# A change to a kernel

A Trainium2 kernel in Tile. Each change is traced through the code before it is run; then its result is given, and at the end why.

## The inputs

From the reference program:

~~~python
D_MODEL = 1024
BATCH = 1
SEQ = 1024
DEPTH = 2
N_MIXERS = 2
HEAD_DIM_A = 64
DIL_GROUPS = ((128, 1), (512, 4), (2048, 16))
HEADS_PER_GROUP_A = 6
N_HEADS_A = HEADS_PER_GROUP_A * len(DIL_GROUPS)
WIDTH_A = N_HEADS_A * HEAD_DIM_A
N_BUCKETS = 32
T5_MAX_DISTANCE = 1024
N_HEADS_B = 16
QK_NOPE_DIM = 64
QK_ROPE_DIM = 32
V_HEAD_DIM = 64
Q_LORA_RANK = 256
KV_LORA_RANK = 128
WIDTH_B = N_HEADS_B * V_HEAD_DIM
IN_B = Q_LORA_RANK + KV_LORA_RANK + QK_ROPE_DIM + WIDTH_B
ROPE_THETA = 10000.0
Q_BLOCK = 128
DEPTH_A = (DEPTH + N_MIXERS - 1) // N_MIXERS
DEPTH_B = DEPTH // N_MIXERS
DEEPNORM_ALPHA = (2.0 * DEPTH) ** 0.25
DEEPNORM_BETA = (8.0 * DEPTH) ** -0.25
LN_EPS = 1e-5
RMS_EPS = 1e-6
NEG_INF = -1e30
kernel_name = "hybrid_dilated_mla_encoder"
_drawn_inputs = setup_inputs
def setup_inputs(seed: int = 0) -> dict:
    key = jax.random.key(seed)
    ks = jax.random.split(key, 20)
    nrm = jax.random.normal
    D = D_MODEL
    x = nrm(ks[0], (BATCH, SEQ, D), jnp.float32)
    c = nrm(ks[1], (BATCH, D), jnp.float32)
    rel_bias = 0.2 * nrm(ks[2], (N_BUCKETS, N_HEADS_A), jnp.float32)
    ada_w = 0.5 * D ** -0.5 * nrm(ks[3], (DEPTH, D, 3 * D), jnp.float32)
    ada_b = 0.02 * nrm(ks[4], (DEPTH, 3 * D), jnp.float32)
    ln_g = 1.0 + 0.05 * nrm(ks[5], (DEPTH, D), jnp.float32)
    ln_b = 0.02 * nrm(ks[6], (DEPTH, D), jnp.float32)
    a_w_in = D ** -0.5 * nrm(ks[7], (DEPTH_A, D, 4 * WIDTH_A), jnp.float32)
    a_w_in = a_w_in.at[:, :, 2 * WIDTH_A:3 * WIDTH_A].multiply(DEEPNORM_BETA)
    a_w_out = DEEPNORM_BETA * WIDTH_A ** -0.5 * nrm(ks[8], (DEPTH_A, WIDTH_A, D), jnp.float32)
    b_w_in = D ** -0.5 * nrm(ks[9], (DEPTH_B, D, IN_B), jnp.float32)
    b_q_norm = 1.0 + 0.05 * nrm(ks[10], (DEPTH_B, Q_LORA_RANK), jnp.float32)
    b_w_uq = Q_LORA_RANK ** -0.5 * nrm(ks[11], (DEPTH_B, Q_LORA_RANK, N_HEADS_B * (QK_NOPE_DIM + QK_ROPE_DIM)), jnp.float32)
    b_kv_norm = 1.0 + 0.05 * nrm(ks[12], (DEPTH_B, KV_LORA_RANK), jnp.float32)
    b_w_ukv = KV_LORA_RANK ** -0.5 * nrm(ks[13], (DEPTH_B, KV_LORA_RANK, N_HEADS_B, QK_NOPE_DIM + V_HEAD_DIM), jnp.float32)
    b_w_ukv = b_w_ukv.at[..., QK_NOPE_DIM:].multiply(DEEPNORM_BETA).reshape(
        DEPTH_B, KV_LORA_RANK, N_HEADS_B * (QK_NOPE_DIM + V_HEAD_DIM))
    b_w_out = DEEPNORM_BETA * WIDTH_B ** -0.5 * nrm(ks[14], (DEPTH_B, WIDTH_B, D), jnp.float32)
    return {"x": x, "c": c, "rel_bias": rel_bias, "ada_w": ada_w, "ada_b": ada_b,
            "ln_g": ln_g, "ln_b": ln_b, "a_w_in": a_w_in, "a_w_out": a_w_out,
            "b_w_in": b_w_in, "b_q_norm": b_q_norm, "b_w_uq": b_w_uq, "b_kv_norm": b_kv_norm,
            "b_w_ukv": b_w_ukv, "b_w_out": b_w_out}
def setup_inputs(seed=0):
    import zlib
    import numpy as np
    out = dict(_drawn_inputs(seed))
    spreads = {}
    factors = {'c': 4.708,
     'rel_bias': 8.0,
     'ada_w': 4.559,
     'ada_b': 8.0,
     'a_w_in': 8.0,
     'a_w_out': 8.0,
     'b_w_in': 5.026,
     'b_q_norm': 8.0,
     'b_w_uq': 8.0,
     'b_kv_norm': 8.0,
     'b_w_ukv': 3.494,
     'b_w_out': 5.159}
    for name, (base, spread) in spreads.items():
        noise = np.random.default_rng([zlib.crc32(name.encode()), seed]).standard_normal(out[name].shape)
        drawn = base * np.exp(spread * noise) if base else spread * noise
        out[name] = __import__('jax').numpy.asarray(drawn.astype(out[name].dtype))
    for name, factor in factors.items():
        out[name] = (out[name] * factor).astype(out[name].dtype)
    return out
~~~

## The kernel

This version passes the check below. Parts that the changes do not touch are left out, as marked.

~~~python
import itertools
import math
import numpy as np
import concourse.bass as bass
import concourse.tile as tile
from concourse import mybir
F32 = mybir.dt.float32
F32R = mybir.dt.float32r
AF = mybir.ActivationFunctionType
ALU = mybir.AluOpType
AX = mybir.AxisListType
PSUM = bass.MemoryType.PSUM
DRAM = bass.MemoryType.DRAM
P = 128
S = 1024
D = 1024
NK = D // P
NPAIR_A = 9
NPAIR_B = 8
ALPHA = math.sqrt(2.0)
NEG = -1e30
MAX_F = 3.0e38
SHARE = ((6, 2), (4, 2), (4, 2)) + ((5, 0),) * 5
AHEAD = 1.08
HALVES = (slice(0, 512), slice(512, 1024))
LAST = (slice(0, 512), slice(512, 768), slice(768, 1024))
FIXED = {mybir.EngineType.PE, mybir.EngineType.SP}
def f32(ap):
    return ap.bitcast(F32)
def weave(*gens):
    live = [[g, 0.0, float(total)] for g, total in gens]
    while live:
        it = min(live, key=lambda e: e[1] / e[2])
        try:
            it[1] += next(it[0])
        except StopIteration:
            live.remove(it)
def steps(gen, n):
    for _ in itertools.islice(gen, n):
        yield 1.0
def chain(*gens):
    for g in gens:
        yield from g
class Trunk:
    def __init__(self, nc, tc, A, out):
        self.nc, self.tc, self.A, self.out = nc, tc, A, out
        self.n = 0
        self.bias = {}
    def nm(self, s):
        self.n += 1
        return f"{s}_{self.n}"
    def gt(self, dt=F32, name="g", shape=(P, 1024)):
        return self.G.tile(list(shape), dt, tag="g", name=self.nm(name))
    def ht(self, dt=F32, name="h", shape=(P, 1024)):
        return self.H.tile(list(shape), dt, tag="h", name=self.nm(name))
    def bank(self, name="b"):
        return self.PS.tile([P, 512], F32, tag="b", name=self.nm(name))
    def mm3(self, out, wh, wl, xh, xl, start, stop):
        mm = self.nc.tensor.matmul
        mm(out, wh, xh, start=start, stop=False)
        mm(out, wh, xl, start=False, stop=False)
        mm(out, wl, xh, start=False, stop=stop)
    def w_load(self, src, width=1024):
        t = self.gt(F32, "wraw")
        self.nc.sync.dma_start(t[:, :width], src)
        return t
    def w_split(self, raw, width=1024, lo_engine=None):
        h, l = self.gt(F32R, "wh"), self.gt(F32R, "wl")
        self.nc.scalar.activation(h[:, :width], raw[:, :width], AF.Copy)
        (lo_engine or self.nc.gpsimd).tensor_tensor(l[:, :width], raw[:, :width], f32(h[:, :width]), op=ALU.subtract)
        return h, l
    def run(self):
        nc, tc, A = self.nc, self.tc, self.A
        with tc.tile_pool(name="C", bufs=1) as self.C, tc.tile_pool(name="G", bufs=33) as self.G, tc.tile_pool(
            name="DR", bufs=1, space=DRAM
        ) as self.DR:
            self.PS_cm = tc.tile_pool(name="PS", bufs=8, space=PSUM)
            self.PS = self.PS_cm.__enter__()
            self.PB_cm = tc.tile_pool(name="PB", bufs=1, space=PSUM)
            with tc.tile_pool(name="KP", bufs=1) as self.KP:
# ... lines 81 to 85 left out
            with tc.manual_schedule(engines=FIXED):
                with tc.tile_pool(name="M", bufs=1) as self.M, tc.tile_pool(name="H", bufs=14) as self.H, tc.tile_pool(
# ... lines 88 to 97 left out
    def consts(self):
        nc, A = self.nc, self.A
        C = self.C
        self.ident = C.tile([P, P], F32, name="ident")
        nc.sync.dma_start(self.ident, A["ident"])
        self.ones = C.tile([P, 1], F32, name="ones")
        nc.gpsimd.memset(self.ones, 1.0)
        self.ones_r = C.tile([P, P], F32R, name="ones_r")
        self.eps = C.tile([P, 2], F32, name="eps")
        nc.gpsimd.memset(self.eps[:, 0:1], 1e-5)
        nc.gpsimd.memset(self.eps[:, 1:2], 1e-6)
        self.sc = C.tile([P, NK], F32, name="sc")
        self.bcol = C.tile([P, NK, 2], F32, name="bcol")
        self.mcol = C.tile([P, NK, 2], F32, name="mcol")
        self.bcol1 = C.tile([P, 4, NK], F32, name="bcol1")
        self.mcol1 = C.tile([P, 2, NK], F32, name="mcol1")
        self.stat = [C.tile([P, 2, 6, 8], F32, name=f"stat{g}") for g in range(3)]
        self.sel = C.tile([P, 3, P], F32R, name="sel")
    def startup(self):
        nc, A, KP = self.nc, self.A, self.KP
# ... lines 118 to 126 left out
        def load_d(dd):
            adas[dd] = [self.gt(F32, "ada") for _ in range(2)]
            for j in range(2):
                sync.dma_start(adas[dd][j], A["ada_ss0"][dd, :, j * 1024 : (j + 1) * 1024])
            xcs[dd] = self.gt(F32, "xc")
            sync.dma_start(xcs[dd], A["xt"][dd])
# ... lines 133 to 142 left out
        def mod_acc(dd):
            a = KP.tile([P, 256], F32, tag="ot", bufs=3, name=self.nm("acc"))
# ... lines 145 to 162 left out
        def mod_col(dd):
            parts = accs.pop(dd)
            pm = self.bank("pm")
            pm = [pm[:, 0:1], (pm[:, 1:2] if len(parts) == 1 else self.bank("pm")[:, 0:1])]
            for i, (w, x) in enumerate(parts):
                for j in range(2):
                    nc.tensor.matmul(pm[j], w[:, j * P : j * P + P], x, start=i == 0, stop=i == len(parts) - 1)
            for j in range(2):
                nc.scalar.activation(self.mcol[:, dd, j : j + 1], pm[j], AF.Identity, bias=self.bcol[:, dd, j : j + 1])
        def u_hi(dd):
            self.uh[dd], self.ul[dd] = self.gt(F32R, "uh"), self.gt(F32R, "ul")
            x, shift, scale = xcs[dd], self.mcol[:, dd, 0:1], self.mcol[:, dd, 1:2]
            for sl in [slice(0, 1024)] if dd else [slice(0, 512), slice(512, 1024)]:
                nc.scalar.activation(self.uh[dd][:, sl], x[:, sl], AF.Identity, bias=shift, scale=scale)
                if dd:
                    nc.scalar.activation(x[:, sl], x[:, sl], AF.Identity, bias=shift, scale=scale)
                else:
                    nc.vector.tensor_scalar(x[:, sl], x[:, sl], scale, shift, op0=ALU.mult, op1=ALU.add)
                    u_lo(dd, sl)
        def u_lo(dd, sl=slice(0, 1024)):
            nc.vector.tensor_tensor(self.ul[dd][:, sl], xcs[dd][:, sl], f32(self.uh[dd][:, sl]), op=ALU.subtract)
        def in_block(dd, blocks=(0, 1, 2)):
            for b in blocks:
# ... lines 186 to 188 left out
                if dd:
                    pairs = [pairs[0], pairs[2], pairs[1]]
                for n, (w, u) in enumerate(pairs):
                    for hf in range(2):
                        nc.tensor.matmul(
                            acc_psum[b][hf], w[:, ks], u[:, hf * 512 : hf * 512 + 512],
                            start=dd == 0 and n == 0, stop=dd == NK - 1 and n == 2,
                        )
        mod_acc(0)
        nc.vector.tensor_scalar(self.bcol[:, :, 1], self.bcol[:, :, 1], 1.0, None, op0=ALU.add)
        whl.append(self.w_split(raws[0]))
        mod_col(0)
        u_hi(0)
        whl.append(self.w_split(raws[1], lo_engine=nc.vector))
        in_block(0, (0, 1))
        mod_acc(1)
        whl.append(self.w_split(raws[2], lo_engine=nc.vector))
        for dd in range(1, NK):
            if dd + 1 < NK:
# ... lines 208 to 231 left out
    def bias_load(self):
        nc, A = self.nc, self.A
        rb = self.rb
        rr = rb[0:32, 0:96].rearrange("a (g h) -> a g h", g=3)[:, :, 0:6]
        nc.sync.dma_start(rr, A["rel_bias"].rearrange("a (g h) -> a g h", g=3))
        oh = self.KP.tile([33, 3 * 512], F32, tag="vt", bufs=1, name="oh")
        nc.sync.dma_start(oh, A["onehot"])
        selr = self.gt(F32, "selr", (P, 3 * P))
        nc.sync.dma_start(selr, A["sel"])
        self.bias_in = rb, oh, selr
    def bias_split(self):
        nc = self.nc
        selr = self.bias_in[2]
        nc.scalar.activation(self.sel.rearrange("a b c -> a (b c)"), selr, AF.Copy)
        self.lines = self.gt(F32, "lines", (96, 512))
        self.lines_d = [self.DR.tile([6, 512], F32, name=f"lines_d{g}") for g in range(3)]
    def bias_line(self, g):
        nc = self.nc
        rb, oh = self.bias_in[:2]
        pl = self.bank("pl")
        nc.tensor.matmul(pl, rb, oh[:, g * 512 : g * 512 + 512], start=True, stop=True)
        rows = slice(32 * g, 32 * g + 6)
        nc.scalar.copy(self.lines[rows, :], pl[rows, :])
    def bias_write(self, g):
        (self.nc.scalar if g else self.nc.sync).dma_start(self.lines_d[g], self.lines[32 * g : 32 * g + 6, :])
    def bias_tile(self, head):
# ... lines 258 to 261 left out
        bt = self.KP.tile([P, 3, 256], F32, tag="bias", bufs=2, name=self.nm("bias"))
        if g == 0:
            for v in range(3):
                nc.sync.dma_start(bt[:, v, :], bass.AP(ld.tensor, base + 1 + 64, [[1, P], [1, 256]]))
            nc.gpsimd.memset(bt[:, 0, 192:256], NEG)
            nc.gpsimd.memset(bt[:, 2, 0:64], NEG)
        elif g == 1:
            for v in range(2):
                nc.sync.dma_start(bt[:, v, :], bass.AP(ld.tensor, base + 1 + 128 * v, [[1, P], [1, 256]]))
        else:
            nc.sync.dma_start(bt[:, 0, 0:128], bass.AP(ld.tensor, base + 129, [[1, P], [1, P]]))
        self.bias[head] = bt
    def a_prefetch(self, b):
        if self.a_next <= b and self.a_next < self.A["wa"].shape[0]:
            self.a_queue[self.a_next] = self.w_load(self.A["wa"][self.a_next])
            self.a_next += 1
    def a_dest(self, p):
        g = p // 3
        d = {}
        if g < 2:
            d["qh"], d["ql"] = [self.gt(F32R, "qh") for _ in range(2)], self.gt(F32R, "ql")
            d["k"] = [self.KP.tile([P, 1152], F32R, tag=f"k{e}", bufs=2, name=self.nm("k")) for e in range(2)]
            d["vT"] = self.KP.tile([P, 1152], F32, tag="vT", bufs=1, name=self.nm("vT"))
# ... lines 285 to 288 left out
        else:
            d["q"] = self.gt(F32, "q2")
            d["k"] = self.KP.tile([P, 1152], F32, tag="k0", bufs=2, name=self.nm("k2"))
            d["vT"] = self.KP.tile([P, 1152], F32, tag="vT", bufs=1, name=self.nm("vT2"))
        return d
    def a_view(self, t, g, hf, pad):
        if g == 0:
            return t[:, pad + hf * 512 : pad + hf * 512 + 512]
        if g == 1:
            return t[:, 0:1024].rearrange("p (r j) -> p j r", r=4)[:, hf * 128 : hf * 128 + 128, :]
        return t[:, 0:1024].rearrange("p (i j) -> p j i", i=8)[:, hf * 64 : hf * 64 + 64, :]
    def a_evac(self, kind, p, d, hf, ps):
        nc = self.nc
        g = p // 3
        src = ps if g == 0 else ps.rearrange("p (j r) -> p j r", r=4 if g == 1 else 8)
        if kind == "v":
            nc.scalar.copy(self.a_view(d["vT"], g, hf, 64), src)
        elif g == 2:
            if kind == "q":
                nc.scalar.activation(self.a_view(d["q"], g, hf, 0), src, AF.Copy, scale=0.125)
# ... lines 309 to 328 left out
    def a_vtok(self, p, d):
        nc = self.nc
        g = p // 3
        nt = 9 if g == 0 else 8
        shape, dt = ([P, 9, 2, P], F32R) if g < 2 else ([P, 8, P], F32)
        d["vt"] = self.KP.tile(shape, dt, tag="vt", bufs=1, name=self.nm("vt"))
        for t0 in range(0, nt, 4):
            m = min(4, nt - t0)
            pv = self.bank("pv")
            for j in range(m):
                nc.tensor.transpose(pv[:, j * P : j * P + P], d["vT"][:, (t0 + j) * P : (t0 + j + 1) * P], self.ident)
            if g == 2:
                nc.scalar.copy(d["vt"][:, t0 : t0 + m, :], pv.rearrange("p (t c) -> p t c", c=P)[:, :m, :])
            else:
                src = pv.rearrange("p (t e c) -> p t e c", e=2, c=64)[:, :m]
                flat = d["vt"].rearrange("p t e c -> p t (e c)")[:, t0 : t0 + m, :]
                hi = flat.rearrange("p t (q c) -> p t q c", c=64)[:, :, 0:4:3, :]
                lo = flat[:, :, 64:192].rearrange("p t (q c) -> p t q c", c=64)
# ... lines 347 to 349 left out
    def a_proj(self, p):
        d = self.a_dst[p] = self.a_dest(p)
        for kind in "qkv":
            for hf, ps, cost in self.a_block():
                if ps is not None:
                    self.a_evac(kind, p, d, hf, ps)
                yield cost
    def a_block(self):
        self.a_cur += 1
        b = self.a_cur
        if b not in self.a_ready:
            self.a_ready[b] = self.w_split(self.a_queue.pop(b))
        h, l = self.a_ready.pop(b)
        self.a_prefetch(b + 1)
        for hf in range(2):
            sl = slice(hf * 512, hf * 512 + 512)
            ps = self.bank("pj")
            for kb in range(NK):
                ks = slice(kb * P, kb * P + P)
                self.mm3(ps, h[:, ks], l[:, ks], self.uh[kb][:, sl], self.ul[kb][:, sl], kb == 0, kb == NK - 1)
                if kb == 3 and hf == 1:
                    self.a_prefetch(b + 2)
                if kb % 2 == 1 and kb != NK - 1:
                    yield hf, None, 1296.0
            if hf == 0 and b + 1 in self.a_queue:
                self.a_ready[b + 1] = self.w_split(self.a_queue.pop(b + 1))
            yield hf, ps, 1296.0
    def a_units(self, p):
        g = p // 3
        return 4 if g < 2 else 2
    def a_attn(self, p):
        nc = self.nc
        g, d = p // 3, self.a_dst[p]
        o = self.o[p] = self.gt(F32, "o")
        stat = self.stat[g]
        n = 8
        st = {}
        stage = self.zq[g == 2]
        def staged(i):
            e, up = i // 4, i % 4
            own = slice(64 * e, 64 * e + 64)
            src = (d["ql"] if g < 2 else d["q"])[own, up * 256 : up * 256 + 256]
            nc.gpsimd.tensor_copy(stage[e][i % 2][own, :], f32(src) if g < 2 else src)
        def front(i):
            e, up = i // 4, i % 4
            zq = stage[e][i % 2]
            hh = (2 * p + e) % 6
            bt = self.bias[2 * p + e]
            ps = self.bank("s")
            w = 256 if g < 2 else 128
            sb = self.KP.tile([P, 512], F32, tag="sb", bufs=3, name=self.nm("sb"))
            for a in range(2):
                t = 2 * up + a
                out = ps[:, a * w : a * w + w]
                qs = slice(t * P, t * P + P)
                if g == 0:
                    kw = slice(t * P, t * P + 256)
                elif g == 1:
                    kw = slice(up * 256, up * 256 + 256)
                if g < 2:
                    nc.tensor.matmul(out, d["qh"][e][:, qs], d["k"][e][:, kw], start=True, stop=False)
                    nc.tensor.matmul(out, zq[:, a * P : a * P + P], d["k"][e][:, kw], start=False, stop=True)
                else:
                    nc.tensor.matmul(out, zq[:, a * P : a * P + P], d["k"][:, qs], start=True, stop=True)
            for a in range(2):
                t = 2 * up + a
                bv = bt[:, (0 if t == 0 else 2 if t == 7 else 1), :] if g == 0 else bt[:, a, :] if g == 1 else bt[:, 0, 0:128]
                bv = bv[:, ::-1]
                nc.vector.tensor_tensor_reduce(
                    sb[:, a * w : a * w + w], ps[:, a * w : a * w + w], bv, op0=ALU.add, op1=ALU.min, scale=-1.0,
                    scalar=MAX_F, accum_out=stat[:, 0, hh, t : t + 1],
                )
            for a in range(2):
                t = 2 * up + a
                nc.scalar.activation(
                    sb[:, a * w : a * w + w], sb[:, a * w : a * w + w], AF.Exp, bias=stat[:, 0, hh, t : t + 1], scale=-1.0,
                    accum_out=stat[:, 1, hh, t : t + 1],
                )
            st[i] = sb
        def middle(i):
            sb = st.pop(i)
            pt = self.bank("t")
            nb = 4 if g < 2 else 2
            for j in range(nb):
                nc.tensor.transpose(pt[:, j * P : j * P + P], sb[:, j * P : j * P + P], self.ident)
            if g == 2:
                h = self.KP.tile([P, 256], F32, tag="ot", bufs=3, name=self.nm("pt2"))
                nc.vector.tensor_copy(h, pt[:, 0:256])
                st[i] = (h, None)
                return
            src = pt.rearrange("p (a b c) -> p a b c", a=2, b=2)
            if g == 0:
                h, l = self.pt0[i % 2]
                vh, vl = (
                    t.rearrange("p (a m) -> p a m", m=384)[:, :, :].rearrange("p a (b c) -> p a b c", c=P)[:, :, 0:3:2, :]
                    for t in (h, l)
                )
            else:
                h, l = self.pt0[i % 2]
                vh, vl = (t[:, 0:512].rearrange("p (b a c) -> p a b c", a=2, b=2) for t in (h, l))
            nc.scalar.copy(vh, src)
            nc.vector.tensor_tensor(vl, src, f32(vh), op=ALU.subtract)
            st[i] = (h, l)
        def back(i):
            e, up = i // 4, i % 4
            h, l = st.pop(i)
            if up % 2 == 0:
                st["o"] = self.bank("o")
            po = st["o"]
            if g == 2:
                for a in range(2):
                    t = 2 * up + a
                    c0 = (up % 2) * 256 + a * P
                    nc.tensor.matmul(
                        po[:, c0 : c0 + P], d["vt"][:, t, :], h[:, a * P : a * P + P], start=True, stop=True
                    )
            else:
                out = po[:, (up % 2) * 256 : (up % 2) * 256 + 256]
                nk = 3 if g == 0 else 2
                for k in range(nk):
                    for x, part in enumerate((h, l)):
                        nc.tensor.matmul(
                            out, d["vt"][:, 2 * up + k, e, :], part[:, k * 256 : k * 256 + 256],
                            start=(k == 0 and x == 0), stop=(k == nk - 1 and x == 1),
                        )
            if up % 2 == 1:
                z = up // 2
                mine, other = slice(64 * e, 64 * e + 64), slice(64 - 64 * e, 128 - 64 * e)
                ov = o[mine, :]
                if g == 0:
                    src, dst = (lambda x: x), ov[:, z * 512 : z * 512 + 512]
                elif g == 1:
                    src = lambda x: x.rearrange("p (r j) -> p r j", r=2)
                    dst = ov.rearrange("p (j r) -> p r j", r=4)[:, 2 * z : 2 * z + 2, :]
                else:
                    src = lambda x: x.rearrange("p (i j) -> p i j", i=4)
                    dst = ov.rearrange("p (j i) -> p i j", i=8)[:, 4 * z : 4 * z + 4, :]
                if g == 2:
                    nc.scalar.copy(dst, src(po[mine, :]))
                else:
                    tmp = self.KP.tile([P, 512], F32, tag="ot", bufs=3, name=self.nm("ot"))
                    nc.scalar.copy(tmp[mine, :], po[other, :])
                    nc.vector.tensor_tensor(dst, src(po[mine, :]), src(tmp[mine, :]), op=ALU.add)
        cost = self.a_cost[g]
        staged(0)
        for i in range(n + 2):
            if i + 1 < n:
                staged(i + 1)
            if i < n:
                front(i)
                if i == 1 and p:
                    self.bias_tile(2 * p + 1)
                if i == 5 and p + 1 < NPAIR_A:
                    self.bias_tile(2 * p + 2)
                yield cost[0]
                if i == 1:
                    yield from self.a_vtok(p, d)
            if 0 <= i - 1 < n:
                middle(i - 1)
                yield cost[1]
            if 0 <= i - 2 < n:
                back(i - 2)
                yield cost[2]
    a_cost = ((480.0, 440.0, 720.0), (480.0, 440.0, 480.0), (480.0, 220.0, 480.0))
    def layer_a_attention(self):
        nc = self.nc
        self.o = {}
        for g in (1, 2):
            self.bias_line(g)
            self.bias_write(g)
        self.rows_d = self.DR.tile([2, 1, 1024], F32, name="rows_d")
        nc.vector.tensor_copy(self.ones_r, self.ones.to_broadcast([P, P]))
        self.pt0 = []
        for i in range(2):
            hl = []
            for x in "hl":
                t = self.KP.tile([P, 768], F32R, name=f"pt0{x}{i}")
                nc.gpsimd.memset(f32(t), 0.0)
                hl.append(t)
            self.pt0.append(hl)
        self.zq = []
        for x, dt in (("r", F32R), ("f", F32)):
            self.zq.append([[self.KP.tile([P, 256], dt, name=f"zq{x}{e}{i}") for i in range(2)] for e in range(2)])
            for e in range(2):
                for t in self.zq[-1][e]:
                    nc.gpsimd.memset(f32(t)[64 - 64 * e : 128 - 64 * e, :], 0.0)
        for p in range(NPAIR_A):
            total = (8 * sum(self.a_cost[p // 3]) + 990.0) * AHEAD
            if p + 1 < NPAIR_A:
                proj = self.a_proj(p + 1)
                if p == 0:
                    for _ in range(3):
                        next(proj)
                work = [(self.a_attn(p), total), (proj, 31104.0)]
                if p == 6:
                    ada = self.ada_first()
                if p >= 6:
                    work.append((steps(ada, 22), 22.0))
                weave(*work)
            else:
                self.early = {}
                weave((self.a_attn(p), total), (self.a_early_gates(2), 20700.0), (steps(ada, 22), 22.0))
    def a_early_gates(self, n):
        for b in range(n):
            t = self.early[b] = self.gt(F32, "graw")
            for hf, ps, cost in self.a_block():
                if ps is not None:
                    self.nc.scalar.copy(t[:, hf * 512 : hf * 512 + 512], ps)
                yield cost
    def merge_lines(self):
        nc = self.nc
        L = [[self.ht(F32, "L", (6, 1024)) for _ in range(3)] for _ in range(2)]
        for g in range(3):
            for s in range(2):
                for hf in range(2):
                    pl = self.bank("pl")
                    for j in range(4):
                        nc.tensor.transpose(
                            pl[0:6, j * P : j * P + P], self.stat[g][:, s, :, 4 * hf + j], self.ident
                        )
                    t = L[s][g]
                    if g == 0:
                        dst, src = t[:, hf * 512 : hf * 512 + 512], pl[0:6, :]
                    elif g == 1:
                        dst = t.rearrange("a (h p r) -> a r h p", h=2, r=4)[:, 2 * hf : 2 * hf + 2]
                        src = pl[0:6, :].rearrange("a (r h p) -> a r h p", r=2, h=2)
# ... lines 576 to 580 left out
        m = self.ht(F32, "negM", (6, 1024))
        V.tensor_tensor(m, n[0], n[1], op=ALU.min)
        V.tensor_tensor(m, m, n[2], op=ALU.min)
        for g in range(3):
            V.tensor_tensor(n[g], m, n[g], op=ALU.subtract)
# ... lines 586 to 592 left out
        for g in range(3):
# ... lines 594 to 597 left out
            V.tensor_tensor(f[32:38, :], n[g], f32(f[0:6, :]), op=ALU.subtract)
            self.fl.append(f)
    def y_block(self, b):
        nc = self.nc
        g, j = b // 3, b % 3
        o = self.o[b]
        for hf in range(2):
            sl = slice(hf * 512, hf * 512 + 512)
            pr = self.bank("pr")
            nc.tensor.matmul(pr, self.sel[:, j, :], self.fl[g][:, sl], start=True, stop=True)
            nc.vector.tensor_tensor(o[:, sl], o[:, sl], pr, op=ALU.mult)
        nc.gpsimd.tensor_tensor(o, o, self.gs.pop(b), op=ALU.mult)
    def ada_rows(self, rows, acc, slots, h, l, bank, row_tile):
        nc, A = self.nc, self.A
        jobs = [(r, hf, k) for r in rows for hf in range(2) for k in range(8)]
        def load(s):
            if s < len(jobs):
                r, hf, k = jobs[s]
                nc.sync.dma_start(slots[s % 3], A["ada_row"][r, k, :, hf * 512 : hf * 512 + 512])
        load(0)
        load(1)
        for s, (r, hf, k) in enumerate(jobs):
            w = slots[s % 3]
            if k == 0:
# ... lines 622 to 630 left out
            if r in (1, 2):
                yield
                pc = bank("pc")
                for j in range(4):
                    nc.tensor.matmul(pc[:, j : j + 1], acc[:, j * P : j * P + P], self.ones, start=True, stop=True)
                js = slice(4 * hf, 4 * hf + 4)
                nc.vector.tensor_tensor(self.mcol1[:, r - 1, js], pc[:, 0:4], self.bcol1[:, r - 1, js], op=ALU.add)
            else:
# ... lines 639 to 643 left out
                pb = bank("pb")
                for n, x in enumerate((h, l)):
                    nc.tensor.matmul(pb, self.ones_r, x, start=n == 0, stop=n == 1)
                nc.vector.tensor_tensor(row, pb[0:1, :], row, op=ALU.add)
                nc.sync.dma_start(self.rows_d[r // 3, :, sl], row)
            yield
    def ada_first(self):
        t = [self.KP.tile([P, 1152], F32, tag="k1", bufs=2, name=self.nm("ada")) for _ in range(2)]
        slots = [t[0][:, 512:1024], t[1][:, 0:512], t[1][:, 512:1024]]
        h, l = self.pt0[0][0][:, 0:512], self.pt0[0][1][:, 0:512]
        row = lambda: self.KP.tile([P, 512], F32, tag="ot", bufs=3, name=self.nm("row"))
        return self.ada_rows(range(3), t[0][:, 0:512], slots, h, l, self.bank, row)
    def ada_last(self):
        t = [self.gt(F32, "ada") for _ in range(3)]
        hl = self.gt(F32R, "adhl")
        slots = [t[1][:, 0:512], t[1][:, 512:1024], t[2][:, 0:512]]
        return self.ada_rows(
            (3,), t[0][:, 0:512], slots, hl[:, 0:512], hl[:, 512:1024], self.mbank, lambda: t[0][:, 512:1024]
        )
    def ada_row(self, r):
        t = self.ht(F32, "row")
        self.nc.sync.dma_start(t, self.rows_d[r].to_broadcast([P, 1024]))
        return t
    def ln_row(self, i):
        t = self.ht(F32, "lnrow")
        self.nc.sync.dma_start(t, self.A["ln"][i : i + 1, :].to_broadcast([P, 1024]))
        return t
    def layer_a_gate(self):
        nc, A = self.nc, self.A
# ... lines 673 to 685 left out
    def layer_a_out(self):
# ... lines 687 to 689 left out
        self.xn_d = self.DR.tile([8, P, 1024], F32, name="xn_d")
        raws, hl, yts, xr = {}, {}, {}, {}
        self.modulation_cols()
        def fetch(w):
            if w < 2 * n:
                raws[w] = self.w_load(A["wo_a"][w % n])
        def prep(w):
            sw, b = divmod(w, n)
            hl[w] = self.w_split(raws.pop(w), lo_engine=nc.vector if sw else nc.gpsimd)
            yt = yts[w] = self.gt(F32R, "yt")
            src = self.o[b][:, sw * 512 : sw * 512 + 512]
            nc.scalar.activation(yt[:, 0:512], src, AF.Copy)
            nc.vector.tensor_tensor(yt[:, 512:1024], src, f32(yt[:, 0:512]), op=ALU.subtract)
        def residual(t):
            xr[t] = self.gt(F32, "xr")
            nc.sync.dma_start(xr[t], A["x"][t * P : t * P + P, :])
        def product(w, i):
            h, l = hl[w]
            yt = yts[w]
            ts = slice(i * P, i * P + P)
            tl = slice(512 + i * P, 512 + i * P + P)
            for hf in range(2):
                ns = slice(hf * 512, hf * 512 + 512)
                self.mm3(ps[i][hf], yt[:, ts], yt[:, tl], h[:, ns], l[:, ns], w % n == 0, w % n == n - 1)
        def gated(i, t):
            z = self.gt(F32, "z")
            for hf in range(2):
                ns = slice(hf * 512, hf * 512 + 512)
                nc.vector.tensor_tensor(z[:, ns], ps[i][hf], gate[:, ns], op=ALU.mult)
            self.waiting.append(self.a_norm(t, z, xr.pop(t)))
        fetch(0)
        fetch(1)
# ... lines 722 to 761 left out
    def a_banks(self):
        return [[self.bank("po") for _ in range(2)] for _ in range(4)]
    def modulation_cols(self):
        V = self.nc.vector
        sh, sc = self.mcol1[:, 0, :], self.mcol1[:, 1, :]
        g, b = self.bcol1[:, 2, :], self.bcol1[:, 3, :]
        V.tensor_scalar(sc, sc, 1.0, None, op0=ALU.add)
        V.tensor_tensor(b, b, sc, op=ALU.mult)
        V.tensor_tensor(sh, b, sh, op=ALU.add)
        V.tensor_tensor(sc, g, sc, op=ALU.mult)
    def pump(self, n=1):
        for _ in range(n):
            self.pumped += 1
            if self.waiting and self.pumped % 2 == 1:
                self.active.append(self.waiting.pop(0))
            for g in list(self.active):
                if next(g, None) is None:
                    self.active.remove(g)
    def norm_stages(self, z, other, a, eps):
        nc = self.nc
        mv = self.M.tile([P, 6], F32, tag="mv", bufs=5, name=self.nm("mv"))
# ... lines 783 to 793 left out
    def a_norm(self, i, z, xr):
        nc = self.nc
        yield from self.norm_stages(z, xr, ALPHA, self.eps[:, 0:1])
        nc.gpsimd.dma_start(self.xn_d[i], z)
        self.u1[i] = z
    def b_lat_weights(self, j):
        if j == 0:
            self.wl = []
        nc = self.nc
        raw = self.ht(F32, "wlraw")
        nc.sync.dma_start(raw[:, 0:832], self.A["wlat"][:, j * 832 : j * 832 + 832])
        h, l = self.ht(F32R, "wlh"), self.ht(F32R, "wll")
        nc.scalar.activation(h[:, 0:832], raw[:, 0:832], AF.Copy)
        nc.gpsimd.tensor_tensor(l[:, 0:832], raw[:, 0:832], f32(h[:, 0:832]), op=ALU.subtract)
        self.wl.append((h, l))
    def layer_b_in(self):
        nc, A = self.nc, self.A
        wl = self.wl
        nb = self.M.tile([P, 384], F32, name="normb")
        nc.sync.dma_start(nb, A["bnorm"].to_broadcast([P, 384]))
        nc.vector.tensor_scalar(nb[:, 0:256], nb[:, 0:256], 96.0**-0.5, None, op0=ALU.mult)
        ktab = self.M.tile([P, 8, 2, 16], F32, name="ktab")
        nc.sync.dma_start(ktab, A["ktab"])
        U = [[(self.gt(F32R, "u1h"), self.gt(F32R, "u1l")) for _ in range(2)] for _ in range(4)]
# ... lines 818 to 840 left out
        def latents(i):
# ... lines 842 to 848 left out
            ss = self.M.tile([P, 4], F32, tag="ss", bufs=2, name=self.nm("ss"))
            tmp = self.M.tile([P, 64], F32, tag="krt", bufs=2, name=self.nm("krt"))
# ... lines 851 to 868 left out
        def latents_t(i):
            t, c = ln[i % 2], i * P
            pt = self.bank("plt")
            for j in range(4):
                nc.tensor.transpose(pt[:, j * P : j * P + P], t[:, j * P : j * P + P], self.ident)
            dst = [(h[:, c : c + P], l[:, c : c + P], slice(0, P), j) for j, (h, l) in enumerate(self.lat)]
            for e, (h, l) in enumerate(self.kb):
                dst.append((h[64:128, c : c + P], l[64:128, c : c + P], slice(64 - 64 * e, 128 - 64 * e), 3))
            for h, l, rows, j in dst:
                src = pt[rows, j * P : j * P + P]
                nc.scalar.copy(h, src)
                nc.vector.tensor_tensor(l, src, f32(h), op=ALU.subtract)
# ... lines 881 to 899 left out
        def gate(b, hf, bank):
            if hf == 0:
                self.gT.append(self.gt(F32, "gT"))
            h, l = ready[b]
            ps = bank("pg")
            for kb in range(NK):
                ks = slice(kb * P, kb * P + P)
                uh, ul = (t[:, (kb % 2) * 512 : (kb % 2) * 512 + 512] for t in U[kb // 2][hf])
                self.mm3(ps, h[:, ks], l[:, ks], uh, ul, kb == 0, kb == NK - 1)
                if 2 <= b <= 4 and kb % 2:
                    next(gate1, None)
                yield 648.0
            nc.scalar.activation(self.gT[b][:, hf * 512 : hf * 512 + 512], ps, AF.Silu)
        gate1 = None
        for b in range(8):
# ... lines 915 to 928 left out
            if b == 0:
                self.kb.append([self.ht(F32R, "kb") for _ in range(2)])
                self.b_rope_rows(2)
            if b == 1:
# ... lines 933 to 940 left out
    def bw_load(self, b):
        t = self.ht(F32, "wgraw")
        self.nc.sync.dma_start(t, self.A["wg_b"][b])
        return t
    def bw_split(self, raw):
        h, l = self.ht(F32R, "wgh"), self.ht(F32R, "wgl")
        self.nc.scalar.activation(h, raw, AF.Copy)
        self.nc.gpsimd.tensor_tensor(l, raw, f32(h), op=ALU.subtract)
        return h, l
    def b_weights(self, p):
        nc, A, BS = self.nc, self.A, self.BS
        raw = BS.tile([P, 640], F32, tag="wuraw", bufs=1, name=self.nm("wuraw"))
        h = BS.tile([P, 640], F32R, tag="wuh", bufs=1, name=self.nm("wuh"))
        l = BS.tile([P, 640], F32R, tag="wul", bufs=1, name=self.nm("wul"))
# ... lines 955 to 959 left out
        if p % 2 == 0:
            raw = BS.tile([P, 256], F32, tag="wvraw", bufs=1, name=self.nm("wvraw"))
            h = BS.tile([P, 256], F32R, tag="wvh", bufs=1, name=self.nm("wvh"))
            l = BS.tile([P, 256], F32R, tag="wvl", bufs=1, name=self.nm("wvl"))
# ... lines 964 to 967 left out
    def b_v(self, quad):
# ... lines 969 to 972 left out
        for j in range(4):
            ps = self.mbank()
            for n in range(2):
                ts = slice((2 * j + n) * P, (2 * j + n) * P + P)
                self.mm3(ps[:, n * 256 : n * 256 + 256], ch[:, ts], cl[:, ts], h, l, True, True)
            yield 660.0
            t = self.vq[j].rearrange("p (a q c) -> p a q c", a=4, c=64)
# ... lines 980 to 983 left out
    def b_rope_rows(self, hd):
        for src, dst in zip(self.kb[(hd - 2) % 3], self.kb[hd % 3]):
            self.nc.gpsimd.dma_start(dst[64:128, :], src[64:128, :])
    def b_product(self, w, c, sl):
        h, l = w
        ps = self.mbank()
        for kb in range(2):
            ws = slice(c + kb * P, c + kb * P + P)
            self.mm3(ps, h[:, ws], l[:, ws], self.lat[kb][0][:, sl], self.lat[kb][1][:, sl], kb == 0, kb == 1)
        return ps
    def b_turn(self, p):
        nc = self.nc
        r1 = self.ht(F32, "rope")
        self.rope = {p: [], p + 1: [r1[64:128, 0:512], r1[64:128, 512:1024]]}
        for hf in range(2):
# ... lines 999 to 1014 left out
            ):
                nc.gpsimd.tensor_tensor(dst, ab[row : row + 32, 0:512], ab[row : row + 32, 512:1024], op=op)
            self.rope[p].append(r0)
    def b_qk(self, p):
        nc = self.nc
# ... lines 1020 to 1026 left out
        def put(dst, sl, src):
            nc.scalar.copy(dst[0][0:64, sl], src)
            nc.vector.tensor_tensor(dst[1][0:64, sl], src, f32(dst[0][0:64, sl]), op=ALU.subtract)
        def rope(hf, part):
            sl = slice(hf * 512, hf * 512 + 512)
            for q in (qe, qo):
                if part == 0:
                    nc.scalar.activation(q[0][64:128, sl], rr[hf], AF.Copy)
                else:
                    nc.gpsimd.tensor_tensor(q[1][64:128, sl], rr[hf], f32(q[0][64:128, sl]), op=ALU.subtract)
# ... lines 1037 to 1039 left out
        for hf in range(2):
# ... lines 1041 to 1044 left out
            put(qo, sl, ps[64:128, :])
            yield 0.0
            rope(hf, 0)
            ps = self.mbank()
            self.mm3(ps, h[:, 256:384], l[:, 256:384], ch[:, sl], cl[:, sl], True, True)
            yield 650.0
            for n, k in enumerate((ke, ko)):
                nc.scalar.copy(k[0][0:64, sl], ps[64 * n : 64 * n + 64, :])
            for n, k in enumerate((ke, ko)):
                nc.vector.tensor_tensor(
                    k[1][0:64, sl], ps[64 * n : 64 * n + 64, :], f32(k[0][0:64, sl]), op=ALU.subtract
                )
            rope(hf, 1)
            yield 0.0
        self.wu.pop(p)
    def mbank(self, name="m"):
        return self.PB.tile([P, 512], F32, tag="t", bufs=4, name=self.nm(name))
    def layer_b_attention(self):
        nc = self.nc
        st = {}
        def front(u):
            hd, t = u // 8, u % 8
            q, k = self.q[hd], self.kb[hd % 3]
            s = self.PB.tile([P, 1024], F32, tag="s", bufs=2, name=self.nm("s"))
            ts = slice(t * P, t * P + P)
            for j in range(2):
                ks = slice(j * 512, j * 512 + 512)
                self.mm3(s[:, ks], q[0][:, ts], q[1][:, ts], k[0][:, ks], k[1][:, ks], True, True)
            if t == 7:
                self.q.pop(hd)
            st[u] = s
        def soft(u):
            s = st[u]
            m = self.M.tile([P, 4], F32, tag="mb", bufs=4, name=self.nm("mb"))
            nc.vector.tensor_reduce(m[:, 0:1], s, axis=AX.X, op=ALU.max, negate=True)
            st[u] = (s, m)
        def expo(u):
            s, m = st[u]
            pr = self.ht(F32, "pr")
            nc.scalar.activation(pr, s, AF.Exp, bias=m[:, 0:1], accum_out=m[:, 1:2])
            st[u] = (pr, m)
        def middle(u):
            pr, m = st.pop(u)
            a = u % 2
            if a == 0:
                st["pt"] = [(self.gt(F32R, "pth"), self.gt(F32R, "ptl")) for _ in range(2)]
                st["den"] = self.M.tile([P, P], F32, tag="den", bufs=3, name=self.nm("den"))
            for j in range(2):
                pt = self.PB.tile([P, 512], F32, tag="t", bufs=4, name=self.nm("t"))
                for c in range(4):
                    kt = 4 * j + c
                    nc.tensor.transpose(pt[:, c * P : c * P + P], pr[:, kt * P : kt * P + P], self.ident)
                h, l = (x.rearrange("p (k q) -> p k q", k=4)[:, :, a * P : a * P + P] for x in st["pt"][j])
                src = pt.rearrange("p (k q) -> p k q", k=4)
                nc.scalar.copy(h, src)
                nc.vector.tensor_tensor(l, src, f32(h), op=ALU.subtract)
            nc.vector.reciprocal(m[:, 2:3], m[:, 1:2])
            nc.gpsimd.tensor_copy(st["den"][:, 64 * a : 64 * a + 64], m[:, 2:3].to_broadcast([P, 64]))
            if a:
                st[("pv", u // 2)] = (st.pop("pt"), st.pop("den"))
        def back(w):
            pts, den = st.pop(("pv", w))
            hd, t0 = w // 4, (w % 4) * 256
            e = hd % 2
            po = self.PB.tile([P, 512], F32, tag="t", bufs=4, name=self.nm("o"))
            nc.tensor.transpose(po[:, 256:384], den, self.ident)
            hq = hd % 4
            n = 0
            for j in range(2):
                for c in range(4):
                    kt = 4 * j + c
                    v = self.vq[kt // 2][:, (kt % 2) * 512 + hq * P : (kt % 2) * 512 + hq * P + P]
                    for x in range(2):
                        nc.tensor.matmul(po[:, 0:256], v, pts[j][x][:, c * 256 : c * 256 + 256], start=n == 0, stop=n == 15)
                        n += 1
            mine, other = slice(64 * e, 64 * e + 64), slice(64 - 64 * e, 128 - 64 * e)
            g = self.gT[hd // 2][mine, t0 : t0 + 256]
            w3 = self.ht(F32, "osum")
            nc.scalar.copy(w3[mine, 0:256], po[other, 0:256])
            nc.scalar.copy(w3[mine, 512:768], po[mine, 0:256])
            for a in range(2):
                qs = slice(a * P, a * P + P)
                nc.vector.tensor_tensor(
                    w3[mine, 256 + a * P : 384 + a * P], po[64 * a : 64 * a + 64, 256:384], g[:, qs], op=ALU.mult
                )
            nc.gpsimd.tensor_tensor(w3[mine, 0:256], w3[mine, 512:768], w3[mine, 0:256], op=ALU.add)
            nc.gpsimd.tensor_tensor(g, w3[mine, 0:256], w3[mine, 256:512], op=ALU.mult)
        nu = 128
        prep, vprep = iter(()), self.b_v(0)
        self.wo, self.woraw, self.yt, self.po = {}, {}, {}, {}
        for u in range(nu + 4):
            p, r = u // 16, u % 16
# ... lines 1137 to 1141 left out
            if p + 1 < NPAIR_B:
                if r == 1:
                    self.b_weights(p + 1)
                if p % 2 and r == 2:
                    prep = self.b_turn(p + 1)
                if r == 8:
                    prep = self.b_qk(p + 1)
            elif u < nu:
                if r in (1, 3, 5, 7):
                    self.b_wo_load((r - 1) // 2)
                elif r in (4, 6, 8, 10):
                    self.b_wo_split((r - 4) // 2, nc.gpsimd)
                if r in (10, 11, 12, 13):
                    self.b_yt(r - 10, 0)
                elif r in (14, 15):
                    for b in (2 * r - 24, 2 * r - 23):
                        self.b_wo_load(b)
# ... lines 1159 to 1165 left out
            if u == nu + 1:
                self.b_out_blocks(1, range(4))
            if u >= 4 and u % 2 == 0 and u < nu + 4:
                back((u - 4) // 2)
            if u % 32 == 2 and 32 < u < nu:
                vprep = self.b_v(u // 32)
            next(vprep, None)
            next(prep, None)
    def b_wo_load(self, b):
        raw = self.woraw[b] = self.ht(F32, "woraw")
        self.nc.sync.dma_start(raw, self.A["wo_b"][b])
    def b_wo_split(self, b, lo_engine):
        self.wo[b] = self.w_split(self.woraw.pop(b), lo_engine=lo_engine)
    def b_yt(self, b, hf):
        nc = self.nc
        src = self.gT[b][:, hf * 512 : hf * 512 + 512]
        y = self.yt[b, hf] = self.gt(F32R, "ytb")
        nc.scalar.activation(y[:, 0:512], src, AF.Copy)
        nc.vector.tensor_tensor(y[:, 512:1024], src, f32(y[:, 0:512]), op=ALU.subtract)
    def b_out_blocks(self, i, blocks, pieces=HALVES):
        if i not in self.po:
            if i < 7:
                self.po[i] = self.PB.tile([P, 1024], F32, tag="s", bufs=2, name=self.nm("po"))
            else:
                self.po[i] = [self.mbank("po") for _ in LAST]
        ts = slice((i % 4) * P, (i % 4) * P + P)
        tl = slice(512 + ts.start, 512 + ts.stop)
        for b in blocks:
            h, l = self.wo[b]
            y = self.yt[b, i // 4]
            for ns in pieces:
                ps = self.po[i][:, ns] if i < 7 else self.po[i][LAST.index(ns)][:, 0 : ns.stop - ns.start]
                self.mm3(ps, y[:, ts], y[:, tl], h[:, ns], l[:, ns], b == 0, b == 7)
    def layer_b_out(self):
        nc = self.nc
# ... lines 1201 to 1208 left out
        def x1(i):
            t = xs[i] = self.ht(F32, "x1")
            nc.sync.dma_start(t, self.xn_d[i])
            nc.gpsimd.tensor_tensor(t, t, rg, op=ALU.mult)
            nc.gpsimd.tensor_tensor(t, t, rb, op=ALU.add)
        def finish(i):
            z, x = self.ht(F32, "zb"), xs.pop(i)
            mv = self.M.tile([P, 6], F32, tag="mv", bufs=5, name=self.nm("mv"))
            nc.vector.tensor_tensor(z, self.po.pop(i), gate, op=ALU.mult)
            nc.vector.scalar_tensor_tensor(z, x, 1.0, z, op0=ALU.mult, op1=ALU.add, accum_out=mv[:, 0:1])
            nc.vector.tensor_scalar(mv[:, 1:2], mv[:, 0:1], -1.0 / D, None, op0=ALU.mult)
# ... lines 1220 to 1226 left out
        def last(i):
            z, w = self.ht(F32, "zb"), self.ht(F32, "xnb")
            mv = self.M.tile([P, 8], F32, name="mvl")
            x = xs.pop(i)
            for n, ns in enumerate(LAST):
                self.b_out_blocks(i, range(8), (ns,))
                ps = self.po[i][n][:, 0 : ns.stop - ns.start]
                nc.vector.tensor_tensor(z[:, ns], ps, gate[:, ns], op=ALU.mult)
                nc.vector.scalar_tensor_tensor(
# ... lines 1236 to 1239 left out
            nc.vector.tensor_scalar(mv[:, 3:4], mv[:, 0:1], mv[:, 2:3], -1.0 / D, op0=ALU.add, op1=ALU.mult)
            for n, ns in enumerate(HALVES):
                nc.scalar.activation(x[:, ns], z[:, ns], AF.Square, bias=mv[:, 3:4], accum_out=mv[:, 4 + n : 5 + n])
            for ns in HALVES:
# ... lines 1244 to 1280 left out
def _arrays(inputs):
    c = np.ascontiguousarray
    I = {k: np.asarray(v) for k, v in inputs.items()}
# ... lines 1284 to 1327 left out
def kernel(**inputs):
    import concourse.bacc as bacc
    from concourse.bass_utils import run_bass_kernel_spmd
    nc = bacc.Bacc("TRN2", target_bir_lowering=False, num_devices=1)
    arrays = _arrays(inputs)
    A = {k: nc.dram_tensor(k, v.shape, mybir.dt.from_np(v.dtype), kind="ExternalInput").ap() for k, v in arrays.items()}
    out = nc.dram_tensor("out", (S, D), F32, kind="ExternalOutput").ap()
    with tile.TileContext(nc, schedule_with_timeline_sim=True) as tc:
        Trunk(nc, tc, A, out).run()
    r = run_bass_kernel_spmd(nc, [arrays], core_ids=[0])
    return r.results[0]["out"].reshape(1, S, D)
~~~

## The check

Each version is built for the chip and then run in the instruction-level simulator with its race detector on. The run must end, and the outputs must be finite and agree with the reference within bounds. A version can fail by a data race, a semaphore race, a deadlock, NaN or inf, wrong values, a read of memory that it has not written, or a refusal by the build. The simulator fills memory that was never written with NaN and refuses most reads of bytes that still belong to an earlier tile. Tile gives a tile its slot at its first write; tiles of one tag take their slots in the order in which the code first writes them, while other ready work may be reordered; a deadlock over slots is found when the kernel is built.

## Change 1, to the kernel above

~~~diff
--- before.py
+++ after.py
@@ -1069,7 +1069,12 @@
             ts = slice(t * P, t * P + P)
             for j in range(2):
                 ks = slice(j * 512, j * 512 + 512)
-                self.mm3(s[:, ks], q[0][:, ts], q[1][:, ts], k[0][:, ks], k[1][:, ks], True, True)
+                mm = nc.tensor.matmul
+                mm(s[:, ks], q[0][:, ts], k[0][:, ks], start=True, stop=False)
+                mm(s[:, ks], q[0][:, ts], k[1][:, ks], start=False, stop=False)
+                for r in range(4):
+                    rs = slice(32 * r, 32 * r + 32)
+                    mm(s[:, ks], q[1][rs, ts], k[0][rs, ks], start=False, stop=r == 3, tile_position=(32 * r, 0))
             if t == 7:
                 self.q.pop(hd)
             st[u] = s
~~~

### Trace

1. The diff has one hunk, in `front(u)` of `layer_b_attention`. The call `self.mm3(s[:, ks], q[0][:, ts], q[1][:, ts], k[0][:, ks], k[1][:, ks], True, True)` becomes two full-height matmuls and a loop of four. The four take `q[1][rs, ts]` and `k[0][rs, ks]`, with `rs` of 32 partitions, `start=False`, `stop=r == 3` and `tile_position=(32 * r, 0)`. The output stays `s[:, ks]`, in tag "s" of PB (`bufs=2`). No pool, tag or semaphore line changes.

2. Is the arithmetic the same? In `mm3` the arguments map as wh=q[0], wl=q[1], xh=k[0], xl=k[1], giving q0·k0 (start), q0·k1 and q1·k0 (stop). The new lines issue q0·k0 with start True, q0·k1, and then q1·k0 over rows 0-31, 32-63, 64-95 and 96-127. Those four ranges cover the contraction of 128 once each with no overlap. The sum is equal up to rounding order, so no term is lost.

3. Shapes: for u=0, hd=0 and t=0, so `ts` is 0:128. For j=0 `ks` is 0:512 and for j=1 it is 512:1024. For r=0 the stationary operand is [32,128] and the moving operand [32,512]; for r=3 both start at partition 96. A middle trip, u=67, has hd=8, t=3, `ts` 384:512 and the same rows. The last, u=127, has hd=15, t=7, `ts` 896:1024. The output is [128,512] F32, 2048 bytes per partition, exactly one bank. The tile `s` of [P,1024] fills two banks, one per j.

4. Are the operands legal? Row starts 0, 32, 64 and 96 match the positions (32r, 0), and the output starts at partition 0, matching column 0. The Trainium skill's TensorE page describes tile positions of that form, tied to the operands' start partitions. Both operands are F32R in SBUF. Nothing printed shows this form being refused.

5. Are the bytes written before the read? `put` writes q[1] rows 0:64 and `rope(hf, 1)` writes rows 64:128. k[0] gets rows 0:64 in `b_qk` and rows 64:128 from `latents_t` or `b_rope_rows`. The old third product read the same 128 rows, and each slice lies inside them. Parts of `b_qk` are left out, but no new name or byte is read, so no new uninitialised read follows from the printed lines.

6. Do the accumulation bits survive? For j=0 the first matmul clears the bank's bits over all four quadrants, overwrites and sets all 512 columns. The five later matmuls have `start=False` and add. j=1 uses the other bank, so its start does not clear j=0's bits. Sequential accumulation would therefore be right.

7. Can the four matmuls run at once? Their positions are (0,0), (32,0), (64,0) and (96,0): four different row groups. TensorE executes matmuls on distinct row groups concurrently, with starts about 4 ns apart, while a stream of N=512 takes hundreds of ns. So r=0 is still emitting columns into the bank when r=1 begins emitting its own.

8. What holds r=1 until r=0 has finished writing? The loop has only the four `mm` calls, with no wait and no intervening instruction on another engine. All are on the PE queue. Program order of start and completion does not separate the writes in time, because the streams overlap.

9. Is that overlap harmful here? All four name the same output `s[:, ks]`: same bank, same columns, all four quadrants (M=128). The skill's PSUM page says different row tiles may not access one bank at once, that software must synchronise them, and that two such writes into one bank × quadrant raise a PSUM collision at four or more fp32 columns per matmul. Here there are 512 columns.

10. Does Tile add the order? Its same-bank serialization works between two engines; two TensorE instructions get queue order only, and row tiles are the stated exception. Here one tile `s` serves all four, so nothing inserts a wait. The finding stands at u=0, j=0, between r=0 and r=1, and repeats in all 128 trips.

11. Neighbours: `soft(u)` and `expo(u)` read `s` on other engines after the last write through tracked dependencies, so those reads close. The full-height q0·k1 matmul just before r=0 uses all row groups, so r=0 cannot share the array with it on a distinct row group.

12. Weighing: values, bytes read and bits close. The unordered writes of different row tiles into one bank do not close, and they are met in the first call of `front`. A refusal of the tiled F32R form by the build is a lesser possibility with no printed support. The forecast is a data race, a PSUM bank conflict between row tiles.

Verdict before the run: it fails with a data race (chance of passing: 10 in 100).

### Result

The version failed with a data race.

~~~text
PsumBankConflict: PSUM bank conflict (core 0): PE WRITE(s_984_6805) and the earlier PE WRITE(s_984_6805) both use PSUM bank 4, partitions 0-31, and nothing orders them: the earlier instruction is PE instruction #3833 and engine PE is only synchronized with PE instructions through #3797. PSUM collision: two Tensor Engine matmuls from different row tiles (stationary operands at SBUF partitions 0 and 32, tiling mode 32x128) write the same PSUM bank quadrant (partitions 0-127 and 0-127) without ordering. The PE array runs different row tiles of one tiling mode concurrently; on trn2 this is NRT error 1004 (PSUM_COLLISION) at 4 or more fp32 columns per matmul and silently wrong sums at 1-2 columns.
Prior Instruction I-6808 :  PE Matmult out=[dt.float32@s_984_6805_set:[[1024, 128], [1, 512]]] in=[dt.float32r@kb_850_5488_set:[[1024, 32], [1, 512]], dt.float32r@q_976_6720_set:[[1024, 32], [1, 128]]] start_tensor_calc=False stop_tensor_calc=False tile_size=(32, 128) tile_position=(0, 0) 
Current Instruction I-6809 :  PE Matmult out=[dt.float32@s_984_6805_set:[[1024, 128], [1, 512]]] in=[dt.float32r@kb_850_5488_set+32768:[[1024, 32], [1, 512]], dt.float32r@q_976_6720_set+32768:[[1024, 32], [1, 128]]] start_tensor_calc=False stop_tensor_calc=False tile_size=(32, 128) tile_position=(32, 0) 
~~~

## Trying a fix

Step 10 of the trace found this: I-6808 is its r=0 and I-6809 its r=1, positions (0, 0) and (32, 0), both on bank 4. PE is synchronized with PE only through #3797, short of #3833. Each row tile must await its predecessor through another engine.

~~~diff
--- before.py
+++ after.py
@@ -1075,4 +1075,6 @@
                 for r in range(4):
                     rs = slice(32 * r, 32 * r + 32)
+                    if r:
+                        nc.vector.tensor_copy(q[1][:, ts], f32(q[1][:, ts]))
                     mm(s[:, ks], q[1][rs, ts], k[0][rs, ks], start=False, stop=r == 3, tile_position=(32 * r, 0))
             if t == 7:
~~~

Each in-place copy overwrites rows that the preceding row tile reads, so it waits for that matmul; the next row tile reads rows the copy wrote, so it waits for the copy. All three neighbouring pairs in each bank become ordered. Six copies per front change no F32R value, because the data is already rounded, and take no new tile or slot. The remaining risk is that the detector does not carry PE's progress through VectorE, which seems unlikely. Chance of passing: 84 in 100.

The patched version passed the check.

The pass confirms that waits through VectorE order the four row tiles; the patched version was not run on a chip. It cures the fault and keeps the split, but gives up the overlap of row tiles within a bank. "Each row tile must await its predecessor through another engine" is too strong: separate PSUM tiles, with the partial sums added afterwards, would avoid the conflict too. No other printed line passes `tile_position`.

## Why change 1 failed

The deciding rule is in the Trainium skill's PSUM page: writes from different row tiles of one tiling mode into one bank × quadrant collide, and software must order them. Before the change, `mm3` formed the third product as one full-height matmul, so there was no second row tile and queue order was enough. A chip would be harmed too, by error 1004; not run there.

The trace in hindsight. Steps 7 to 10 decided it, and the failing run met the pair, r=0 and r=1, that step 10 predicted.

The failing run settles the lesser possibility of a refusal in step 12: the F32R matmuls with `tile_position` were built and reached the simulator. The pass of the patched version bears out steps 2 and 6, since the four pieces add up within the bounds once they are ordered. It also supports step 5, which rested partly on left-out lines of `b_qk`: no unwritten read was reported.

Step 11 inferred that the full-height matmul before r=0 cannot share the array with it. The patched version leaves that pair with no added wait, and the detector raised no conflict there.

To carry over. When matmuls run in different row tiles of one tiling mode, as when one matmul is split along its contraction, check whether they write the same PSUM bank and quadrant: queue order on TensorE does not keep the writes of different row tiles apart, and Tile adds no direct wait between two that write one tile, though an access on another engine that must wait for the one, and for which the other must wait, orders them.
